# A change to a kernel

A Trainium2 kernel in raw Bass. Each change is traced through the code before it is run; then its result is given, and at the end why.

## The inputs

From the reference program:

~~~python
D_MODEL = 1024
BATCH = 1
SEQ = 256
DEPTH = 1
HEAD_DIM = 64
N_FOX_HEADS = 8
N_DSA_HEADS = 8
N_IDX_HEADS = 4
IDX_DIM = 64
TOPK_MAX = 256
Q_BLOCK = 128
N_BUCKETS = 32
MAX_DISTANCE = 128
D_FF = 4 * D_MODEL
EPS = 1e-6
FOX_W = N_FOX_HEADS * HEAD_DIM
DSA_W = N_DSA_HEADS * HEAD_DIM
SPLIT_SIZES = [
    FOX_W, FOX_W, FOX_W,
    N_FOX_HEADS,
    DSA_W, DSA_W, DSA_W,
    N_IDX_HEADS * IDX_DIM,
    IDX_DIM,
    N_IDX_HEADS,
    D_MODEL, D_MODEL,
]
D_IN = int(sum(SPLIT_SIZES))
SPLIT_POINTS = [int(v) for v in np.cumsum(SPLIT_SIZES)[:-1]]
DEPTH_2 = 2
CHUNK = 64
MEM_LEN = 256
N_A_LAYERS = DEPTH_2 // 2
N_B_LAYERS = DEPTH_2 - N_A_LAYERS
MEM_HEADS = 4
MEM_HEAD_DIM = 64
MEM_W = MEM_HEADS * MEM_HEAD_DIM
MAIN_W = D_MODEL - MEM_W
CONV_W = MAIN_W
CONV_K = 3
DIFF_HEAD_DIM = 64
DIFF_HEADS = MAIN_W // (2 * DIFF_HEAD_DIM)
DIFF_QK = DIFF_HEADS * DIFF_HEAD_DIM
ROPE_DIM = DIFF_HEAD_DIM // 4
ROPE_THETA = 500000.0
D_FF_2 = 4 * D_MODEL
SUBLN_EPS = 1e-5
def setup_inputs(seed=0):
    out = dict(first_inputs(seed))
    for name, value in second_inputs(seed + 1).items():
        if name != "x":
            out[name + "_2"] = value
    return out
def setup_inputs(seed=0):
    import zlib
    import numpy as np
    out = dict(_drawn_inputs(seed))
    spreads = {}
    factors = {'g_norm1': 3.106,
     'b_forget': 4.674,
     'g_norm2': 2.995,
     'norm_mlp_2': 4.221,
     'b_q_norm_2': 8.0,
     'b_lam_2': 3.909,
     'b_subln_2': 8.0,
     'kv_norm_2': 6.675,
     'k_norm_2': 8.0,
     'mem_norm_2': 8.0,
     'mem_q_norm_2': 8.0,
     'mem_k_norm_2': 8.0}
    for name, (base, spread) in spreads.items():
        noise = np.random.default_rng([zlib.crc32(name.encode()), seed]).standard_normal(out[name].shape)
        drawn = base * np.exp(spread * noise) if base else spread * noise
        out[name] = __import__('jax').numpy.asarray(drawn.astype(out[name].dtype))
    for name, factor in factors.items():
        out[name] = (out[name] * factor).astype(out[name].dtype)
    return out
~~~

## The kernel

This version passes the check below. Parts that the changes do not touch are left out, as marked.

~~~python
from contextlib import ExitStack
import numpy as np
import concourse.bass as bass
from concourse import mybir
F32 = mybir.dt.float32
F32R = mybir.dt.float32r
ALU = mybir.AluOpType
ACT = mybir.ActivationFunctionType
AX = mybir.AxisListType
P = 128
T = 256
TT = T // P
D = 1024
KT = D // P
HD = 64
HEADS = 8
# ... lines 17 to 24 left out
EPS = 1e-6
# ... lines 26 to 29 left out
C_QF, C_KF, C_VF, C_F = 0, 512, 1024, 1536
C_QD, C_KD, C_VD = 1544, 2056, 2568
C_QI, C_KI, C_WI = 3080, 3336, 3400
# ... lines 33 to 39 stand in the diff
MLP_LOOPS = 3
BODY = 8
ADA_UNITS = 24
ADA_FIRST = 8
# ... lines 44 to 53 left out
def plan_units(w):
    units = []
    def n_unit(name, src, col, user, pieces=None):
# ... lines 57 to 59 left out
    def k_unit(name, src, row, col, user=None):
        rows = src[row:row + 512, col:col + 512].rearrange("(k p) n -> p k n", p=P)
# ... lines 62 to 108 left out
    mlp("mlp2", w["w_up"][1], w["w_down"][1])
    return units
# ... lines 111 to 117 stand in the diff
        + [f"{what}{h - (what == 'oT')}" for h in range(1, DIFF_HEADS) for what in ("pv", "oT")] + ["oT5", "sum7"])
# ... lines 119 to 125 stand in the diff
G_FOX, G_DSA, G_M0, G_M1 = 0, 4, 8, 10
class Count:
# ... lines 128 to 141 left out
def host_tables():
    t = np.arange(P)
    ident = np.eye(P, dtype=np.float32)
# ... lines 145 to 150 left out
    half = 8
# ... lines 152 to 164 left out
    large = 16 + (np.log(np.maximum(n, 1).astype(np.float32) / np.float32(16)) / np.float32(np.log(8.0))
                  * np.float32(16)).astype(np.int32)
    bucket = np.where(n < 16, n, np.minimum(large, 31))
    buckets = np.zeros((33, 384), np.float32)
# ... lines 169 to 175 stand in the diff
    slot_of, value_of, slot_count = {}, {}, [0] * RING
    for i, (kind, n) in enumerate(loads):
        slot_count[i % RING] += 16 * (len(units[n][2]) if kind == "w" else 1)
        slot_of[kind, n], value_of[kind, n] = i % RING, slot_count[i % RING]
    assert all(slot_of["w", n] == n % RING for n in range(N_MLP0, N_UNITS))
    lin_bank, before, evac_value = [], [], []
    emptied, order = {"a": 0, "v": 0}, []
# ... lines 183 to 189 left out
    misc_no = {name: i for i, name in enumerate(MISC)}
    power_no = {name: i for i, name in enumerate(POWERS)}
    spread_no = {name: i for i, name in enumerate(SPREAD)}
# ... lines 193 to 199 left out
    with ctx:
        def sb(name, shape, dt=F32):
            return ctx.enter_context(nc.sbuf_tensor(name, shape, dt))
        def sem(name):
            return ctx.enter_context(nc.semaphore(name))
# ... lines 205 to 207 left out
        xT = sb("xT", [P, KT, T])
        h_hi = sb("h_hi", [P, KT, T], F32R)
        h_lo = sb("h_lo", [P, KT, T], F32R)
        u_hi = sb("u_hi", [P, KT, T], F32R)
        u_lo = sb("u_lo", [P, KT, T], F32R)
        fresh = sb("fresh", [P, 2, 512])
        qk = sb("qk", [P, 8, T])
        v_tok = sb("v_tok", [P, TT, 512])
        big = sb("big", [P, 16, T])
        head_bias = sb("head_bias", [P, HEADS, 384])
        idx = sb("idx", [P, 384])
        probs = sb("probs", [P, 2, 512])
        probsT = sb("probsT", [P, 2, 512])
        y_tok = sb("y_tok", [P, TT, 512])
# ... lines 222 to 228 stand in the diff
        ada_late = sb("ada_late", [P, 2, T])
        stat = sb("stat", [P, 96])
        top8 = sb("top8", [P, 2, 8])
        minus_half = sb("minus_half", [P, 1])
        rel = sb("rel", [P, 8])
        def flat(t, a, b):
# ... lines 235 to 245 stand in the diff
        lam_in = big[:, 9, :].rearrange("p (a d) -> p a d", a=4)
        diff_v = flat(big, 0, 6).rearrange("p (t n) -> p t n", t=TT)
        diff_q = big[:, 10:16, :]
        chunk_mask = head_bias[:, 4, :]
# ... lines 250 to 275 stand in the diff
        f_in, f_exp, f_ln, f_ready, sel_ready, f_bc, f_copied, fox_bias = (sem(s) for s in (
            "f_in", "f_exp", "f_ln", "f_ready", "sel_ready", "f_bc", "f_copied", "fox_bias"))
        idx_mm, idx_relu, idx_added, picked, dsa_bias = (sem(s) for s in (
            "idx_mm", "idx_relu", "idx_added", "picked", "dsa_bias"))
        score_mm, score_max, exp_done, turned, turned_copied, y_turned, y_copied = (sem(s) for s in (
            "score_mm", "score_max", "exp_done", "turned", "turned_copied", "y_turned", "y_copied"))
        branch_done, half_done = sem("branch_done"), sem("half_done")
# ... lines 283 to 289 stand in the diff
        block = ctx.enter_context(nc.Block())
        @block.sync
        def _(sp):
# ... lines 293 to 298 left out
            def slot_free(kind, n):
# ... lines 300 to 302 left out
                kind, m = loads[i]
                if kind == "w":
                    sp.wait_ge(lo_w, m + 1)
                elif m < ADA_FIRST:
                    sp.wait_ge(ada_used, m + 1)
                else:
                    sp.wait_ge(ada_part_sum, m - ADA_FIRST + 1)
            def load_unit(n):
                slot_free("w", n)
                for at, src in units[n][2]:
                    sp.dma_start(slot_view(n, at, src.shape[-1]), src).then_inc(raw_full[slot_of["w", n]], 16)
            def load_ada(a):
# ... lines 315 to 317 left out
                sp.dma_start(w_raw[:, s, :].rearrange("p (k n) -> p k n", k=KT), cols).then_inc(raw_full[s], 16)
# ... lines 319 to 321 left out
            def load_mlp(n0, up, down):
# ... lines 323 to 326 left out
                with sp.Fori(0, MLP_LOOPS) as turn:
                    for k in range(BODY):
# ... lines 329 to 333 left out
                        sp.wait_ge(lo_w, free)
# ... lines 335 to 337 left out
                        else:
                            c0 = 512 * (k % 2)
                            sp.dma_start(w_raw[:, n % RING, :].rearrange("p (j k n) -> p j k n", j=1, k=4),
                                         down_rows[:, bass.ds(at, 1), :, c0:c0 + 512]).then_inc(raw_full[n % RING], 16)
# ... lines 342 to 350 stand in the diff
            sp.dma_start(buckets[0:33, :], tables["buckets"]).then_inc(small_in, 16)
            load(("a", 3), ("w", 15))
            sp.wait_ge(misc_read, misc_no["row"] + 1)
            sp.dma_start(bass.AP(bias_dram.tensor, bias_dram.offset, [[P * SKEW, HEADS], [SKEW, P], [1, 384]]),
                         bias_row[0:HEADS, :].unsqueeze(1).to_broadcast([HEADS, P, 384])).then_inc(bias_out, 16)
            sp.wait_ge(bias_out, 16)
            sp.wait_ge(ada_ready, 1)
# ... lines 358 to 364 left out
            sp.dma_start(flat(big, 6, 9)[:, 0:2 * T + P], tables["rope"]).then_inc(late_in, 16)
            sp.dma_start(big[:, 9, :], vectors["b_lam"].partition_broadcast(P)).then_inc(late_in, 16)
            sp.dma_start(chunk_mask, tables["chunks"]).then_inc(late_in, 16)
# ... lines 368 to 377 stand in the diff
            def mm(dst, lhsT, rhs, start, stop):
                return pe.matmul(dst, lhsT, rhs, start=start, stop=stop, skip_group_check=True)
            def into_misc(name):
                if misc_no[name]:
                    pe.wait_ge(misc_read, misc_no[name])
            def start_unit(n, turn):
                pe.wait_ge(lo_w, n + 1 if turn is None else turn * BODY + (n + 1))
                if before[n]:
                    user, value = before[n]
                    pe.wait_ge(evac_a if user == "a" else evac_v, value if turn is None else turn * 4 + value)
            def product(n, hi, lo, first_tile=0, banks=None, start=True, turn=None, bank_order=False, job=None,
# ... lines 389 to 402 left out
                for at, (kt, nt, i) in enumerate(steps):
                    if job is not None and kt % 2 == 0 and nt == 0 and i != 2:
                        pair = (kt - tiles_first) % kts // 2
                        pe.wait_ge(fresh_lo if i == 1 else fresh_hi, job + pair + 1)
# ... lines 407 to 425 left out
            def ada_row_unit(a):
                slot = slot_of["a", a]
                tiles = w_raw[:, slot, :].rearrange("p (k n) -> p k n", k=KT)
                pe.wait_ge(raw_full[slot], value_of["a", a])
                if a % 2 == 0 and a:
                    pe.wait_ge(ada_copied, a // 2)
                for kt in range(KT):
                    last = mm(ps_ada[0:1, (a % 2) * T:(a % 2) * T + T], vec[:, V_C + kt:V_C + kt + 1], tiles[:, kt, :],
                              kt == 0 and a % 2 == 0, kt == KT - 1)
                last.then_inc(ada_used, 1)
            def ada_columns(a):
# ... lines 437 to 439 left out
                last.then_inc(ada_done, 1)
            def ada_unit(a):
                pe.wait_ge(ada_part_sum, a - ADA_FIRST + 1)
                if a == ADA_FIRST:
                    pe.wait_ge(ada_ready, 1)
                for nt in range(2):
                    last = mm(ps_ada[:, 2 * a + nt:2 * a + nt + 1], ada_late[:, a % 2, nt * P:nt * P + P], ones[:, 0:1],
                              True, True)
                last.then_inc(ada_done, 1)
# ... lines 449 to 455 stand in the diff
                                  q == 0 and i == 0 and tt == 0, q == 3 and i == 1)
                last.then_inc(misc_full if q == 3 else sq_used, 1)
            def spread_sum(s, bank):
                name = f"sum{s}"
                pe.wait_ge(root_ready, power_no[name] + 1)
                if bank is ps_ada:
                    pe.wait_ge(spread_read, spread_no[name])
                for tt in range(TT):
                    at = root_at[name] + tt
                    last = mm(bank[:, tt * P:tt * P + P], root[:, at:at + 1].to_broadcast([P, P]), ident, True, True)
                last.then_inc(spread_full, 1)
            def qk_squares(name, n):
                into_misc("qk." + name)
                pe.wait_ge(evac_a, evac_value[n])
# ... lines 470 to 473 left out
                last.then_inc(misc_full, 1)
            def spread_qk(name, bank):
                name = "qk." + name
                pe.wait_ge(root_ready, power_no[name] + 1)
                if bank is ps_ada:
                    pe.wait_ge(spread_read, spread_no[name])
# ... lines 480 to 490 left out
            def to_T(dst_banks, src, sem_done, wait_q=None):
                for q, dst in enumerate(dst_banks):
                    if wait_q:
                        wait_q(q)
                    for i in range(2):
                        for tt in range(TT):
                            c0 = (2 * q + i) * P
                            last = pe.transpose(dst[:, i * T + tt * P:i * T + tt * P + P], src[:, tt, c0:c0 + P], ident)
                    last.then_inc(sem_done, 1)
# ... lines 500 to 506 left out
            def attention(name, n_pairs, q_tile, k_tile, values, blocks, span, filler):
                scores(q_tile(0), k_tile(0), span)
                for g in range(n_pairs):
                    filler(g)
                    G = pairs.up() - 1
# ... lines 512 to 522 left out
                    for odd in range(2):
                        pe.wait_ge(turned_copied, 2 * G + odd + 1)
                        for tt in range(TT):
                            mine = [(s, c0) for t, s, c0 in blocks if t == tt]
                            for i, (s, c0) in enumerate(mine):
                                at = (2 * odd + tt) * HD
                                last = mm(ps_misc[:, at:at + HD], probsT[:, odd, c0:c0 + P], values(2 * g + odd, s),
# ... lines 530 to 558 stand in the diff
                ada_columns(a)
            product_tok(3, u_hi, u_lo)
            qk_squares("mem1", 2)
            for n in range(N_IDX, N_GF):
# ... lines 563 to 571 left out
                if n == 5:
                    into_misc("wi")
                    pe.wait_ge(evac_a, evac_value[4])
                    for tt in range(TT):
                        last = pe.transpose(ps_misc[:, tt * P:tt * P + P], f_raw[:, tt * P:tt * P + P], ident)
# ... lines 577 to 583 stand in the diff
                            last = mm(acc[h][:, c0:c1], qi[base:base + HD, h // 2, tt * P:tt * P + P],
                                      ki[base:base + HD, 0:c1 - c0], True, True)
# ... lines 586 to 594 left out
                if n == 9:
                    into_misc("row")
                    pe.wait_ge(small_in, 48)
                    mm(ps_misc[0:HEADS, 0:384], rel[0:33, :], buckets[0:33, :], True, True).then_inc(misc_full, 1)
# ... lines 599 to 603 left out
            pe.wait_ge(evac_a, evac_value[11])
# ... lines 605 to 608 left out
            pe.wait_ge(misc_read, misc_no["fox3"] + 1)
# ... lines 610 to 731 left out
            pe.wait_ge(fresh_ready, J_YM1 + 1)
            pe.wait_ge(evac_a, evac_value[N_V + 2])
            d_scores(0)
            for h in range(DIFF_HEADS):
# ... lines 736 to 752 left out
                last.then_inc(misc_full, 1)
# ... lines 754 to 756 left out
            for i in range(4):
                product(N_O1 + i, u_hi, u_lo, job=J_YM1 if i == 0 else None, tiles_first=6)
                if i >= 1:
# ... lines 760 to 776 stand in the diff
                ins.then_inc(chain_a, 1)
                act.wait_ge(chain_a, 1)
# ... lines 779 to 785 left out
            def split_w(n, turn=None):
                if n >= N_UNITS:
                    return
                at = lambda value, per: value if turn is None else turn * per + value
                slot = slot_of["w", n]
                act.wait_ge(raw_full[slot], at(value_of["w", n], 32))
                if n >= RING:
                    act.wait_ge(unit_done, at(n - RING + 1, BODY))
                act.activation(w_hi[:, n % RING, :], w_raw[:, slot, :], ACT.Copy).then_inc(hi_w, 1)
                if n in ada_after:
                    scale_ada(ada_after[n])
            def split_h(job, hi, tile, turn=None, free=None):
                at = lambda value, per: value if turn is None else turn * per + value
                act.wait_ge(fresh_ready, at(job + 1, 4))
                if free:
                    act.wait_ge(unit_done, at(free, BODY))
                act.activation(flat(hi, tile, tile + 2), fresh[:, job % 2, :], ACT.Copy).then_inc(fresh_hi, 1)
            def evac(n, dst, func=ACT.Copy, scale=1.0):
                act.wait_ge(unit_done, n + 1)
                act.activation(dst, lin[lin_bank[n]][:, :], func, scale=scale).then_inc(evac_a, 1)
            def evac_qk(name, n, dst):
# ... lines 807 to 809 left out
                if i >= 2:
                    act.wait_ge(misc_full, misc_no[QK_NORMS[i - 2]] + 1)
# ... lines 812 to 819 stand in the diff
                for q in range(4):
                    act.wait_ge(xt_ready, 4 * (s - 2) + q + 1)
                    square_pair(s, q, flat(xT, 2 * q, 2 * q + 2))
            def exps(G, span, from_bank=False):
                for odd in range(2):
# ... lines 825 to 828 left out
                    for tt, (c0, c1) in enumerate(span):
                        at = 2 * odd + tt
                        last = act.activation(probs[:, odd, c0:c1], (acc[odd] if from_bank else probs[:, odd, :])[:, c0:c1],
                                              ACT.Exp, bias=stat[:, S_NMAX + at:S_NMAX + at + 1],
                                              accum_out=stat[:, S_SUM + 4 * (G % 2) + at:S_SUM + 4 * (G % 2) + at + 1])
                    last.then_inc(exp_done, 1)
            def copy_turned(name, g, G, width):
                before_me = misc_no[f"{name}{g}"]
                for odd in range(2):
                    h = 2 * G + odd
                    act.wait_ge(turned, h + 1)
                    if g >= 1:
                        act.wait_ge(misc_full, before_me)
# ... lines 842 to 866 stand in the diff
            split_w(0)
# ... lines 868 to 889 stand in the diff
            split_w(5)
            evac(3, flat(mem_v[:, 1], 0, 2))
# ... lines 892 to 898 stand in the diff
            evac(5, v_tok[:, 0, :], scale=HD ** -0.5)
            act.wait_ge(f_in, 1)
            link(act.activation(f_low[64:64 + HEADS, :], f_low[64:64 + HEADS, :], ACT.Exp))
            act.activation(f_low[64:64 + HEADS, :], f_low[64:64 + HEADS, :], ACT.Ln, bias=1.0).then_inc(f_ln, 1)
            split_w(9)
            evac(6, flat(qk, 0, 2), scale=HD ** -0.5)
            act.wait_ge(misc_full, misc_no["qk.mem1"] + 1)
            for h in range(IDX_HEADS):
# ... lines 907 to 909 left out
                act.activation(probs[:, h % 2, 0:384], acc[h][:, 0:384], ACT.Relu).then_inc(idx_relu, 1)
# ... lines 911 to 914 left out
            for q in range(4):
                act.wait_ge(f_bc, 4)
                act.activation(head_bias[:, 2 * q:2 * q + 2, 128:384], acc[q][:, :].rearrange("p (h s) -> p h s", h=2),
                               ACT.Copy, scale=-1.0).then_inc(f_copied, 1)
            split_w(12)
            evac(9, flat(qk, 6, 8))
            for n in (10, 11):
# ... lines 922 to 924 left out
                act.activation(v_tok[:, :, c0:c0 + 256], lin[lin_bank[n]][:, :].rearrange("p (t c) -> p t c", t=TT),
                               ACT.Copy).then_inc(evac_a, 1)
# ... lines 927 to 967 left out
            def mlp(n0, job_u, ahead=AHEAD):
                def up_step(n, step, turn=None, first=0):
                    at = lambda value, per: value if turn is None else turn * per + value
                    job = job_u + 2 * step
# ... lines 972 to 1050 left out
            def d_exps(h):
                act.wait_ge(d_max, h + 1)
                for m in range(2):
                    p = head_bias[:, 2 * (h % 2) + m, :]
                    for tt, (c0, c1) in enumerate(CAUSAL_SPAN):
                        at = 4 * (h % 2) + 2 * m + tt
                        last = act.activation(p[:, c0:c1], p[:, c0:c1], ACT.Exp, bias=stat[:, S_DNMAX + at:S_DNMAX + at + 1],
                                              accum_out=stat[:, S_DSUM + at:S_DSUM + at + 1])
# ... lines 1059 to 1061 left out
            for h in range(DIFF_HEADS):
                act.wait_ge(d_turned, h + 1)
                if h >= 2:
                    act.wait_ge(misc_full, misc_no[f"pv{h - 2}"] + 1)
                act.activation(probsT[:, h % 2, 0:384], ps_ada[:, 0:384], ACT.Copy).then_inc(d_copied, 1)
# ... lines 1067 to 1077 left out
            for i in range(4):
                if i < 3:
                    split_w(N_O1 + i + AHEAD)
                act.wait_ge(xt_ready, 20 + i + 1)
                square_pair(7, i, flat(xT, 2 * i, 2 * i + 2))
# ... lines 1083 to 1093 stand in the diff
                pool.wait_ge(fresh_hi, job + 1 if turn is None else turn * 4 + (job + 1))
                pool.tensor_tensor(flat(lo, tile, tile + 2), fresh[:, job % 2, :], flat(hi, tile, tile + 2).bitcast(F32),
                                   ALU.subtract).then_inc(fresh_lo, 1)
            def power(name):
                pool.wait_ge(misc_read, misc_no[name] + 1)
                at, width = root_at[name], 2 if name.startswith("sum") else 8
                pool.tensor_tensor(root[:, at:at + width], root[:, at:at + width],
                                   minus_half[:, 0:1].to_broadcast([P, width]), ALU.pow).then_inc(root_ready, 1)
# ... lines 1102 to 1110 left out
            def link(ins):
                ins.then_inc(chain_g, 1)
                pool.wait_ge(chain_g, chain.up())
            def ada_unit(a):
                tiles = w_raw[:, slot_of["a", a], :].rearrange("p (k n) -> p k n", k=KT)
                pool.wait_ge(ada_scaled, a - ADA_FIRST + 1)
                for half in (4, 2):
                    link(pool.tensor_tensor(tiles[:, 0:half, :], tiles[:, 0:half, :], tiles[:, half:2 * half, :], ALU.add))
                if a >= ADA_FIRST + 2:
                    pool.wait_ge(ada_done, a - 1)
# ... lines 1121 to 1138 stand in the diff
            for a in range(ADA_FIRST, 14):
                ada_unit(a)
# ... lines 1141 to 1143 left out
            pool.tensor_tensor(head_bias[:, :, 2 * P:3 * P], head_bias[:, :, 2 * P:3 * P], mask, ALU.add).then_inc(fox_bias, 1)
# ... lines 1145 to 1150 left out
            pool.wait_ge(score_max, HEADS)
            pool.tensor_tensor(head_bias[:, :, 0:P], toeplitz[:, :, P:2 * P], idx[:, 0:P].unsqueeze(1).to_broadcast([P, HEADS, P]),
                               ALU.add)
            pool.tensor_tensor(head_bias[:, :, P:3 * P], toeplitz, idx[:, P:3 * P].unsqueeze(1).to_broadcast([P, HEADS, 2 * P]),
                               ALU.add).then_inc(dsa_bias, 1)
# ... lines 1156 to 1211 left out
        def _(dve):
            chain = Count()
            def link(ins):
                ins.then_inc(chain_v, 1)
                dve.wait_ge(chain_v, chain.up())
            def split_w(n, turn=None):
                if n >= N_UNITS:
                    return
                dve.wait_ge(hi_w, n + 1 if turn is None else turn * BODY + (n + 1))
                dve.tensor_tensor(w_lo[:, n % RING, :], w_raw[:, slot_of["w", n], :], w_hi[:, n % RING, :].bitcast(F32),
                                  ALU.subtract).then_inc(lo_w, 1)
            def from_misc(name):
                dve.wait_ge(misc_full, misc_no[name] + 1)
            def mean_square(name, eps=EPS):
                from_misc(name)
                width, count = (2, D) if name.startswith("sum") else (8, HD)
                dve.tensor_scalar(root[:, root_at[name]:root_at[name] + width], ps_misc[:, 0:width], 1.0 / count, eps,
                                  ALU.mult, ALU.add).then_inc(misc_read, 1)
            def fresh_slot(job):
# ... lines 1231 to 1242 stand in the diff
                        for i in range(2):
                            k = 2 * q + i
                            last = dve.tensor_scalar(dst[:, i * T:i * T + T], dst[:, i * T:i * T + T], shift[:, k:k + 1], None,
                                                     ALU.add)
                    last.then_inc(fresh_ready, 1)
            def rstd_read():
                dve.drain().then_inc(spread_read, 1)
            def qk_scale(name, dst, gain, bank):
                dve.wait_ge(spread_full, spread_no["qk." + name] + 1)
# ... lines 1252 to 1254 left out
            def rope_add(name, dst):
# ... lines 1256 to 1258 left out
                last.then_inc(misc_read, 1)
                dve.wait_ge(misc_read, misc_no["rope." + name] + 1)
                i = rope_no["rope." + name]
                dve.wait_ge(rope_cos, i + 1)
                dve.tensor_tensor(dst, rope_sin, rope_cosines[:, i % 2, :], ALU.add).then_inc(rope_done, 1)
# ... lines 1264 to 1281 left out
            def attended(name, g, G, y_free=None):
# ... lines 1283 to 1286 left out
                for odd in range(2):
                    for tt in range(TT):
                        at, c0 = 2 * odd + tt, (2 * g + odd) * HD
                        last = dve.tensor_scalar(y_tok[:, tt, c0:c0 + HD], ps_misc[:, at * HD:at * HD + HD],
                                                 stat[:, S_INV + at:S_INV + at + 1], None, ALU.mult)
                last.then_inc(misc_read, 1)
# ... lines 1293 to 1325 stand in the diff
            dve.wait_ge(ada_ready, 1)
# ... lines 1327 to 1333 stand in the diff
            split_w(5)
            split_w(6)
# ... lines 1336 to 1339 left out
            dve.wait_ge(evac_a, evac_value[4])
            dve.wait_ge(small_in, 48)
# ... lines 1342 to 1349 left out
            last.then_inc(misc_read, 1)
            dve.wait_ge(f_ln, 1)
            link(dve.scalar_tensor_tensor(out=z, in0=z, scalar=0.0, in1=low, op0=ALU.min, op1=ALU.subtract))
            dve.tensor_tensor_scan(f_cum[64:64 + HEADS, :], ones[64:64 + HEADS, 0:1].to_broadcast([HEADS, T]), z, 0.0,
                                   ALU.mult, ALU.add).then_inc(f_ready, 1)
            dve.wait_ge(f_ready, 1)
            split_w(9)
            for h in range(IDX_HEADS):
# ... lines 1358 to 1360 left out
                for tt, (c0, c1) in enumerate(CAUSAL_SPAN):
                    wi = stat[:, S_WI + 4 * tt + h:S_WI + 4 * tt + h + 1]
# ... lines 1363 to 1533 left out
            for i in range(3):
# ... lines 1535 to 1537 left out
                dst = fresh_slot(J_CONV + i)
# ... lines 1539 to 1652 left out
            def o_take(h):
                job = J_DIFF + h // 2
                from_misc(f"oT{h}")
                dst = fresh_slot(job)[:, (h % 2) * T:(h % 2) * T + T]
                dve.tensor_scalar(dst, ps_misc[:, 0:T], vec[:, V_SUBLN:V_SUBLN + 1], None, ALU.mult).then_inc(misc_read, 1)
                if h % 2:
                    dve.drain().then_inc(fresh_ready, 1)
# ... lines 1660 to 1678 left out
            dve.wait_ge(spread_full, spread_no["sum7"] + 1)
            normed(J_H7, vec[:, V_MLP + 8:V_MLP + 16], ps_ada)
            rstd_read()
            mlp(N_MLP2, J_MLP2, ahead=AHEAD - 1)
# ... lines 1683 to 1693 stand in the diff
    from concourse import mybir as _mybir
    from concourse.bass_utils import run_bass_kernel_spmd as _run
    nc = _bacc.Bacc("TRN2", target_bir_lowering=False, num_devices=1)
    arrays = {}
    def give(name, a):
# ... lines 1699 to 1710 stand in the diff
~~~

## The check

Each version is built for the chip and then run in the instruction-level simulator with its race detector on. The run must end, and the outputs must be finite and agree with the reference within bounds. A version can fail by a data race, a semaphore race, a deadlock, NaN or inf, wrong values, a read of memory that it has not written, or a refusal by the build. The simulator fills memory that was never written with NaN and refuses most reads of bytes that still belong to an earlier tile.

## Change 1, to the kernel above

~~~diff
--- before.py
+++ after.py
@@ -33,7 +33,7 @@
 C_GF, C_GD = 3404, 4428
 V_C, V_ADA, V_G1, V_G2, V_GF, V_MIX, V_MLP, V_KV, V_MEM = 0, 8, 56, 64, 72, 80, 96, 112, 120
 V_CONV, V_SUBLN, V_BQ, V_K, V_MQ, V_MK = 128, 146, 147, 148, 149, 151
-VEC_ROWS2 = 25
+V_COLUMNS = 153
 RING = 4
 AHEAD = 3
 FF_STEPS = FF // 512
@@ -111,7 +111,7 @@
 N_MEM, N_IDX, N_FOX, N_GF, N_DSA, N_GD, N_BR, N_OUT, N_MLP0 = 0, 4, 6, 12, 16, 22, 26, 30, 34
 N_QM0, N_CONV, N_O0, N_MLP1, N_K, N_Q, N_V, N_O1, N_MLP2 = 66, 67, 76, 80, 112, 115, 119, 122, 126
 N_UNITS = 158
-MISC = (["vec", "qk.mem0", "sum1", "qk.mem1", "wi", "row"] + [f"fox{g}" for g in range(4)]
+MISC = (["sum0", "sum1", "qk.mem0", "qk.mem1", "wi", "row"] + [f"fox{g}" for g in range(4)]
         + [f"dsa{g}" for g in range(4)] + ["sum2", "sum3", "sum4", "qk.qm0", "mem0.0", "mem0.1", "sum5", "sum6",
            "qk.k0", "qk.k1", "qk.k2", "rope.k0", "qk.qm1", "rope.k1", "qk.q0", "rope.k2", "qk.q1", "qk.q2", "rope.q0",
            "rope.q1", "mem1.0", "rope.q2", "mem1.1", "pv0"]
@@ -119,7 +119,7 @@
 POWERS = [m for m in MISC if m[:3] in ("sum", "qk.")]
 QK_NORMS = [m for m in MISC if m.startswith("qk.")]
 ROPES = [m for m in MISC if m.startswith("rope.")]
-SPREAD = ["sum1", "qk.mem0", "qk.mem1"] + [m for m in POWERS if m not in ("sum1", "qk.mem0", "qk.mem1")]
+SPREAD = POWERS
 J_MEM, J_H1, J_FOX, J_DSA, J_MERGED, J_H2, J_MLP0 = 0, 4, 8, 10, 12, 16, 20
 J_H4, J_YM0, J_CONV, J_H5, J_MLP1 = 36, 40, 41, 44, 48
 J_KV, J_MIX1, J_YM1, J_DIFF, J_H7, J_MLP2 = 64, 68, 72, 73, 76, 80
@@ -169,7 +169,7 @@
     buckets[bucket, np.arange(384)] = dist >= 0
     buckets[32] = np.where(dist >= 0, 0, MASKED)
     return {"consts": consts, "chunks": chunks, "rope": rope, "buckets": buckets}
-def two_blocks(nc, x, w, vectors, tables, out):
+def two_blocks(nc, x, mem, w, vectors, tables, out):
     units = plan_units(w)
     assert len(units) == N_UNITS
     loads = plan_loads()
@@ -222,7 +222,7 @@
         mem_k = sb("mem_k", [P, 2, 2, T])
         mem_v = sb("mem_v", [P, 2, TT, MEM_W])
         consts = sb("consts", [P, 4 * P])
-        vec = sb("vec", [P, 2 * P])
+        vec = sb("vec", [P, V_COLUMNS])
         ada = sb("ada", [P, 48])
         gs = sb("gs", [P, 2, KT])
         root = sb("root", [P, root_columns])
@@ -235,11 +235,9 @@
             return t[:, a:b, :].rearrange("p a n -> p (a n)")
         ident, ones, heads2, causal = (consts[:, i * P:i * P + P] for i in range(4))
         ada_row = flat(big, 0, 8)[0:1, :]
-        mem_tok = flat(qk, 0, 8).rearrange("p (t n) -> p t n", t=TT)
-        x_tok = flat(head_bias, 0, HEADS)[:, 0:TT * D].rearrange("p (t n) -> p t n", t=TT)
-        out_tok = x_tok
+        memT = qk
         qi, ki = v_tok[:, 0, :].rearrange("p (a n) -> p a n", a=2), v_tok[:, 1, 0:T]
-        f_cum, rows, f_raw, f_low = y_tok[:, 0, 0:T], y_tok[:, 0, T:2 * T], y_tok[:, 1, 0:T], y_tok[:, 1, T:2 * T]
+        f_cum, f_raw, f_low = y_tok[:, 0, 0:T], y_tok[:, 1, 0:T], y_tok[:, 1, T:2 * T]
         buckets, bias_row = probsT[:, 0, 0:384], probsT[:, 1, 0:384]
         toeplitz = big[:, 8:16, :]
         cosT, sinT, perm = big[:, 6, :], big[:, 7, :], big[:, 8, 0:P]
@@ -250,26 +248,24 @@
         rope_sin = flat(head_bias, 0, 2)[:, 0:2 * T]
         rope_cosines = flat(head_bias, 5, 8)[:, 0:4 * T].rearrange("p (a n) -> p a n", a=2)
         head_ones = heads2.rearrange("p (h d) -> p h d", d=HD)[:, :, 0]
-        S_MEM, S_WI, S_MAX, S_NMAX, S_SUM, S_INV, S_DOT, S_LAM, S_NLAM = 0, 8, 16, 20, 24, 32, 36, 38, 40
+        S_WI, S_MAX, S_NMAX, S_SUM, S_INV, S_DOT, S_LAM, S_NLAM = 8, 16, 20, 24, 32, 36, 38, 40
         S_DMAX, S_DNMAX, S_DSUM, S_DINV, S_OSS, S_ORSTD = 44, 52, 60, 68, 76, 80
         bank = [ctx.enter_context(nc.psum_tensor(f"bank{i}", [P, 512], F32)) for i in range(8)]
         lin, acc, ps_ada, ps_misc = bank[0:2], bank[2:6], bank[6], bank[7]
         SKEW = 384 + 1
         bias_dram = nc.dram_tensor("bias_rows", (HEADS, P * SKEW), F32, kind="Internal").ap()
         raw_full = [sem(f"raw_full{s}") for s in range(RING)]
-        consts_in, rows_in, mem_in, x_in, small_in = (sem(s) for s in (
-            "consts_in", "rows_in", "mem_in", "x_in", "small_in"))
+        consts_in, vec_in, x_in, small_in = (sem(s) for s in ("consts_in", "vec_in", "x_in", "small_in"))
+        mem_in = [sem(f"mem_in{i}") for i in range(2)]
         bias_out, bias_in, late_in, y_out = (sem(s) for s in ("bias_out", "bias_in", "late_in", "y_out"))
         hi_w, lo_w, unit_done, evac_a, evac_v = (sem(s) for s in ("hi_w", "lo_w", "unit_done", "evac_a", "evac_v"))
         fresh_ready, fresh_hi, fresh_lo = sem("fresh_ready"), sem("fresh_hi"), sem("fresh_lo")
         chain_v, chain_a, chain_g = sem("chain_v"), sem("chain_a"), sem("chain_g")
         misc_full, misc_read = sem("misc_full"), sem("misc_read")
-        filled, vec_ready = sem("filled"), sem("vec_ready")
-        mem_sq, mem_var, mem_rstd, mem_scaled, mem_turned = (sem(s) for s in (
-            "mem_sq", "mem_var", "mem_rstd", "mem_scaled", "mem_turned"))
+        vec_ready = sem("vec_ready")
         ada_used, ada_copied, ada_scaled, ada_part_sum = (sem(s) for s in (
             "ada_used", "ada_copied", "ada_scaled", "ada_part_sum"))
-        ada_done, ada_ready, x_turned = sem("ada_done"), sem("ada_ready"), sem("x_turned")
+        ada_done, ada_ready = sem("ada_done"), sem("ada_ready")
         xt_ready, sq_ready, sq_used, root_ready, spread_full, spread_read = (sem(s) for s in (
             "xt_ready", "sq_ready", "sq_used", "root_ready", "spread_full", "spread_read"))
         qk_normed, rope_cos, rope_done = (sem(s) for s in ("qk_normed", "rope_cos", "rope_done"))
@@ -283,7 +279,6 @@
         lam_dots, lam_exp = sem("lam_dots"), sem("lam_exp")
         d_score, d_max, d_exp, mixed, d_turned, d_copied, o_copied, o_sq, o_var, o_rstd, o_scaled = (sem(s) for s in (
             "d_score", "d_max", "d_exp", "mixed", "d_turned", "d_copied", "o_copied", "o_sq", "o_var", "o_rstd", "o_scaled"))
-        out_turned, out_copied = sem("out_turned"), sem("out_copied")
         CAUSAL_BLOCKS, CAUSAL_SPAN = [(0, 0, 0), (1, 0, 128), (1, 1, 256)], [(0, 128), (128, 384)]
         FULL_BLOCKS, FULL_SPAN = [(0, 0, 0), (0, 1, 128), (1, 0, 256), (1, 1, 384)], [(0, 256), (256, 512)]
         ada_after = {loads[i - 1][1]: a for i, (kind, a) in enumerate(loads) if kind == "a" and a >= ADA_FIRST}
@@ -342,9 +337,11 @@
                 for n in range(n0 + 30, n0 + 32):
                     load_unit(n)
             sp.dma_start(consts[:, :], tables["consts"]).then_inc(consts_in, 16)
-            sp.dma_start(mem_tok, vectors["mem"].rearrange("(t p) d -> p t d", p=P)).then_inc(mem_in, 16)
+            for half in range(2):
+                sp.dma_start(memT[:, 4 * half:4 * half + 4, :], mem[:, 4 * half:4 * half + 4, :]).then_inc(mem_in[half], 16)
+            sp.dma_start(vec[:, :], tables["vec"]).then_inc(vec_in, 16)
             load(("w", 0), ("a", 0))
-            sp.dma_start(x_tok, x.rearrange("(t p) d -> p t d", p=P)).then_inc(x_in, 16)
+            sp.dma_start(xT[:, :, :], x).then_inc(x_in, 16)
             load(("w", 1), ("w", 2))
             sp.dma_start(rel[0:32, :], vectors["rel_bias"].rearrange("(b h) -> b h", h=HEADS)).then_inc(small_in, 16)
             sp.dma_start(rel[64:64 + HEADS, 0:1], vectors["b_forget"].rearrange("(h o) -> h o", o=1)).then_inc(small_in, 16)
@@ -368,10 +365,10 @@
             for n in range(N_K, N_MLP2):
                 load_unit(n)
             load_mlp(N_MLP2, w["w_up"][1], w["w_down"][1])
-            for tt in range(TT):
-                sp.wait_ge(out_copied, 2 * tt + 2)
-                sp.dma_start(out.rearrange("(t p) d -> p t d", p=P)[:, tt, :], out_tok[:, tt, :]).then_inc(y_out, 16)
-            sp.wait_ge(y_out, 32)
+            for q in range(4):
+                sp.wait_ge(xt_ready, 24 + q + 1)
+                sp.dma_start(out[:, 2 * q:2 * q + 2, :], xT[:, 2 * q:2 * q + 2, :]).then_inc(y_out, 16)
+            sp.wait_ge(y_out, 64)
         @block.tensor
         def _(pe):
             pairs = Count()
@@ -449,7 +446,7 @@
             def add_squares(s, q):
                 if q == 0:
                     into_misc(f"sum{s}")
-                pe.wait_ge(sq_ready, 4 * (s - 1) + q + 1)
+                pe.wait_ge(sq_ready, 4 * s + q + 1)
                 for i in range(2):
                     for tt in range(TT):
                         last = mm(ps_misc[:, tt:tt + 1], probs[:, q % 2, i * T + tt * P:i * T + tt * P + P], ones[:, 0:1],
@@ -530,29 +527,21 @@
                                           i == 0, i == len(mine) - 1)
                     last.then_inc(misc_full, 1)
             pe.wait_ge(consts_in, 16)
-            pe.wait_ge(rows_in, 16 * 19)
-            pe.transpose(ps_misc[:, 0:P], rows[:, 0:P], ident)
-            pe.transpose(ps_misc[:, P:2 * P], rows[:, P:2 * P], ident).then_inc(misc_full, 1)
-            pe.wait_ge(mem_scaled, 2)
-            to_T(acc, mem_tok, mem_turned)
+            for q in range(4):
+                add_squares(0, q)
+            spread_sum(0, acc[0])
             pe.wait_ge(vec_ready, 1)
             product(0, u_hi, u_lo, job=J_MEM)
             ada_row_unit(0)
+            for q in range(4):
+                add_squares(1, q)
             product_tok(1, u_hi, u_lo)
             qk_squares("mem0", 0)
+            spread_sum(1, acc[3])
             ada_row_unit(1)
-            pe.wait_ge(x_in, 16)
-            to_T(acc, x_tok, x_turned, lambda q: pe.wait_ge(fresh_ready, q + 1))
             ada_row_unit(2)
-            add_squares(1, 0)
-            add_squares(1, 1)
             product(2, u_hi, u_lo)
-            add_squares(1, 2)
-            add_squares(1, 3)
-            for a in range(3, 6):
-                ada_row_unit(a)
-            spread_sum(1, acc[0])
-            for a in range(6, ADA_FIRST):
+            for a in range(3, ADA_FIRST):
                 ada_row_unit(a)
             pe.wait_ge(ada_copied, 4)
             for a in range(ADA_FIRST):
@@ -577,7 +566,7 @@
                     last.then_inc(misc_full, 1)
                 if n == 6:
                     pe.wait_ge(evac_a, evac_value[5])
-                    pe.wait_ge(spread_read, 3)
+                    pe.wait_ge(spread_read, 4)
                     for h in range(IDX_HEADS):
                         base = HD * (h % 2)
                         for tt, (c0, c1) in enumerate(CAUSAL_SPAN):
@@ -760,17 +749,6 @@
                     add_squares(7, i - 1)
             add_squares(7, 3)
             mlp(N_MLP2, 7, J_H7, J_MLP2)
-            for tt in range(TT):
-                for q in range(2):
-                    pe.wait_ge(xt_ready, 24 + 2 * q + 2)
-                    if tt == 1 and q == 0:
-                        pe.wait_ge(spread_read, len(SPREAD))
-                    if tt == 0 and q == 0:
-                        pe.wait_ge(evac_a, emptied["a"])
-                    dst = (lin[0], lin[1], ps_ada, ps_misc)[2 * tt + q]
-                    for i in range(4):
-                        last = pe.transpose(dst[:, i * P:i * P + P], xT[:, 4 * q + i, tt * P:tt * P + P], ident)
-                    last.then_inc(out_turned, 1)
         @block.scalar
         def _(act):
             def link(ins):
@@ -812,8 +790,8 @@
                 act.activation(probs[:, i % 2, :], lin[lin_bank[n]][:, :], ACT.Square).then_inc(evac_a, 1)
             def square_pair(s, q, src):
                 if q >= 2:
-                    act.wait_ge(sq_used, 3 * (s - 1) + q - 1)
-                elif s > 1:
+                    act.wait_ge(sq_used, 3 * s + q - 1)
+                elif s:
                     act.wait_ge(misc_full, misc_no[f"sum{s - 1}"] + 1)
                 act.activation(probs[:, q % 2, :], src, ACT.Square).then_inc(sq_ready, 1)
             def square_x(s):
@@ -842,25 +820,9 @@
                     act.activation(probsT[:, odd, 0:width], acc[2 + odd][:, 0:width], ACT.Copy).then_inc(turned_copied, 1)
             def sigmoid_unit(n, tile):
                 evac(n, flat(big, tile, tile + 2), ACT.Tanh, 0.5)
-            act.wait_ge(filled, 1)
-            at = 0
-            for name, count in (("c", 8), ("b_ada", 48), ("g_norm1", 8), ("g_norm2", 8), ("g_final", 8),
-                                ("norm_mix", 16), ("norm_mlp", 16), ("kv_norm", 8), ("mem_norm", 8)):
-                act.dma_start(rows[at:at + count, 0:P], vectors[name].rearrange("(r p) -> r p", p=P)).then_inc(rows_in, 16)
-                at += count
-            act.dma_start(rows[0:18, P:2 * P], vectors["a_conv"].rearrange("(r p) -> r p", p=P)).then_inc(rows_in, 16)
-            act.dma_start(rows[18:19, P:2 * P], vectors["b_subln"].rearrange("(r p) -> r p", p=P)).then_inc(rows_in, 16)
-            at = 19
-            for name, count in (("b_q_norm", 1), ("k_norm", 1), ("mem_q_norm", 2), ("mem_k_norm", 2)):
-                for side in range(2):
-                    act.dma_start(rows[at:at + count, P + HD * side:P + HD * side + HD],
-                                 vectors[name].rearrange("(r p) -> r p", p=HD)).then_inc(rows_in, 16)
-                at += count
-            act.wait_ge(mem_in, 16)
-            for tt in range(TT):
-                last = act.activation(flat(xT, 4 * tt, 4 * tt + 4), mem_tok[:, tt, :], ACT.Square,
-                                      accum_out=stat[:, S_MEM + tt:S_MEM + tt + 1])
-            last.then_inc(mem_sq, 1)
+            for q in range(4):
+                act.wait_ge(mem_in[q // 2], 16)
+                square_pair(0, q, flat(memT, 2 * q, 2 * q + 2))
             def copy_ada(i):
                 act.wait_ge(ada_used, 2 * i + 2)
                 act.activation(ada_row[:, 512 * i:512 * i + 512], ps_ada[0:1, :], ACT.Copy).then_inc(ada_copied, 1)
@@ -868,22 +830,18 @@
             for q in range(4):
                 split_h(J_MEM + q, u_hi, 2 * q)
             split_w(1)
+            act.wait_ge(x_in, 16)
+            for q in range(4):
+                square_pair(1, q, flat(xT, 2 * q, 2 * q + 2))
+            act.wait_ge(misc_full, misc_no["sum1"] + 1)
             evac_qk("mem0", 0, flat(mem_k[:, 0], 0, 2))
             evac(1, flat(mem_v[:, 0], 0, 2))
             copy_ada(0)
-            act.wait_ge(misc_full, misc_no["qk.mem0"] + 1)
-            act.wait_ge(mem_turned, 4)
-            for q in range(4):
-                act.wait_ge(x_turned, q + 1)
-                act.activation(flat(xT, 2 * q, 2 * q + 2), acc[q][:, :], ACT.Copy)
-                square_pair(1, q, acc[q][:, :])
-                if q == 1:
-                    split_w(2)
+            split_w(2)
             for i in range(1, 4):
                 copy_ada(i)
             split_w(3)
             split_w(4)
-            act.wait_ge(misc_full, misc_no["sum1"] + 1)
             evac_qk("mem1", 2, flat(mem_k[:, 1], 0, 2))
             for q in range(4):
                 split_h(J_H1 + q, h_hi, 2 * q)
@@ -892,7 +850,6 @@
             split_w(6)
             split_w(7)
             act.wait_ge(unit_done, 5)
-            act.wait_ge(misc_full, misc_no["vec"] + 1)
             act.activation(ki, lin[lin_bank[4]][:, 0:T], ACT.Copy)
             act.activation(f_raw, lin[lin_bank[4]][:, T:2 * T], ACT.Copy).then_inc(evac_a, 1)
             split_w(8)
@@ -1083,11 +1040,6 @@
             for q in range(4):
                 split_h(J_H7 + q, h_hi, 2 * q)
             mlp(N_MLP2, J_MLP2, AHEAD - 1)
-            for i in range(4):
-                act.wait_ge(out_turned, i + 1)
-                tt, q = i // 2, i % 2
-                act.activation(out_tok[:, tt, 512 * q:512 * q + 512], (lin[0], lin[1], ps_ada, ps_misc)[i][:, :], ACT.Copy)\
-                    .then_inc(out_copied, 1)
         @block.gpsimd
         def _(pool):
             def split_h(job, lo, hi, tile, turn=None):
@@ -1121,18 +1073,15 @@
                 pool.tensor_tensor(ada_late[:, a % 2, :], tiles[:, 0, :], tiles[:, 1, :], ALU.add).then_inc(ada_part_sum, 1)
             pool.memset(minus_half[:, :], -0.5)
             pool.memset(rel[:, :], 1.0)
-            pool.memset(rows, 0.0).then_inc(filled, 1)
             pool.memset(f_cum, 0.0)
-            pool.wait_ge(mem_var, 1)
-            pool.tensor_tensor(stat[:, S_MEM:S_MEM + 2], stat[:, S_MEM:S_MEM + 2], minus_half[:, 0:1].to_broadcast([P, 2]),
-                               ALU.pow).then_inc(mem_rstd, 1)
-            for q in range(4):
-                split_h(J_MEM + q, u_lo, u_hi, 2 * q)
-            power("qk.mem0")
-            pool.wait_ge(x_turned, 4)
+            pool.wait_ge(consts_in, 16)
             pool.tensor_copy(head_bias[:, :, 0:P], ident[:, 64:64 + HEADS].unsqueeze(2).to_broadcast([P, HEADS, P]))\
                 .then_inc(sel_ready, 1)
+            power("sum0")
+            for q in range(4):
+                split_h(J_MEM + q, u_lo, u_hi, 2 * q)
             power("sum1")
+            power("qk.mem0")
             for q in range(4):
                 split_h(J_H1 + q, h_lo, h_hi, 2 * q)
             power("qk.mem1")
@@ -1231,12 +1180,12 @@
                 if job >= 2:
                     dve.wait_ge(fresh_lo, job - 1)
                 return fresh[:, job % 2, :]
-            def normed(job, gains, rstd, shift=None):
+            def normed(job, gains, rstd, shift=None, src=xT):
                 for q in range(4):
                     dst = fresh_slot(job + q)
                     for i in range(2):
                         k = 2 * q + i
-                        last = dve.scalar_tensor_tensor(out=dst[:, i * T:i * T + T], in0=xT[:, k, :], scalar=gains[:, k:k + 1],
+                        last = dve.scalar_tensor_tensor(out=dst[:, i * T:i * T + T], in0=src[:, k, :], scalar=gains[:, k:k + 1],
                                                         in1=rstd[:, 0:T], op0=ALU.mult, op1=ALU.mult)
                     if shift is not None:
                         link(last)
@@ -1293,33 +1242,20 @@
             def y_copy(job, bank_no, y_no):
                 dve.wait_ge(y_turned, y_no)
                 dve.tensor_copy(fresh_slot(job), acc[bank_no][:, :]).then_inc(fresh_ready, 1)
-            from_misc("vec")
-            dve.tensor_copy(vec[:, :], ps_misc[:, 0:2 * P]).then_inc(misc_read, 1)
-            dve.wait_ge(misc_read, 1)
+            dve.wait_ge(vec_in, 16)
             dve.tensor_scalar(vec[:, V_BQ:V_BQ + 1], vec[:, V_BQ:V_BQ + 1], HD ** -0.5, None, ALU.mult)
             dve.tensor_scalar(vec[:, V_SUBLN:V_SUBLN + 1], vec[:, V_SUBLN:V_SUBLN + 1], 1.0 - LAM_INIT, None, ALU.mult)
             dve.tensor_scalar(vec[:, V_MQ:V_MQ + 2], vec[:, V_MQ:V_MQ + 2], HD ** -0.5, None, ALU.mult).then_inc(vec_ready, 1)
-            dve.wait_ge(mem_sq, 1)
-            dve.tensor_scalar(stat[:, S_MEM:S_MEM + 2], stat[:, S_MEM:S_MEM + 2], 1.0 / D, EPS, ALU.mult, ALU.add)\
-                .then_inc(mem_var, 1)
-            dve.wait_ge(mem_rstd, 1)
-            for tt in range(TT):
-                dve.tensor_scalar(mem_tok[:, tt, :], mem_tok[:, tt, :], stat[:, S_MEM + tt:S_MEM + tt + 1], None, ALU.mult)\
-                    .then_inc(mem_scaled, 1)
-            dve.wait_ge(vec_ready, 1)
+            mean_square("sum0")
+            dve.wait_ge(spread_full, spread_no["sum0"] + 1)
+            dve.wait_ge(mem_in[1], 16)
+            normed(J_MEM, vec[:, V_MEM:V_MEM + 8], acc[0], src=memT)
+            rstd_read()
             split_w(0)
-            for q in range(4):
-                dst = fresh_slot(J_MEM + q)
-                dve.wait_ge(mem_turned, q + 1)
-                for i in range(2):
-                    k = 2 * q + i
-                    last = dve.tensor_scalar(dst[:, i * T:i * T + T], acc[q][:, i * T:i * T + T], vec[:, V_MEM + k:V_MEM + k + 1],
-                                             None, ALU.mult)
-                last.then_inc(fresh_ready, 1)
             split_w(1)
+            mean_square("sum1")
             mean_square("qk.mem0")
             split_w(2)
-            mean_square("sum1")
             split_w(3)
             dve.wait_ge(ada_done, ADA_FIRST)
             dve.tensor_tensor(ada[:, 0:16], ps_ada[:, 0:16], vec[:, V_ADA:V_ADA + 16], ALU.add).then_inc(ada_ready, 1)
@@ -1327,7 +1263,7 @@
             link(dve.scalar_tensor_tensor(out=gs[:, 0, :], in0=ada[:, 8:16], scalar=1.0, in1=vec[:, V_G1:V_G1 + 8],
                                           op0=ALU.add, op1=ALU.mult))
             dve.wait_ge(spread_full, spread_no["sum1"] + 1)
-            normed(J_H1, gs[:, 0, :], acc[0], ada[:, 0:8])
+            normed(J_H1, gs[:, 0, :], acc[3], ada[:, 0:8])
             rstd_read()
             split_w(4)
             mean_square("qk.mem1")
@@ -1683,11 +1619,10 @@
 _WEIGHTS = {"w_ada": "w_ada", "w_in": "w_in", "w_branch_fox": "w_branch_fox", "w_branch_dsa": "w_branch_dsa",
             "w_out": "w_out", "w_mlp1": "w_mlp1", "w_mlp2": "w_mlp2", "a_w_in": "a_w_in_2", "b_w_q": "b_w_q_2",
             "w_kv": "w_kv_2", "w_mem_kv": "w_mem_kv_2", "w_o": "w_o_2", "w_up": "w_up_2", "w_down": "w_down_2"}
-_VECTORS = {"c": "c", "b_ada": "b_ada", "g_norm1": "g_norm1", "g_norm2": "g_norm2", "g_final": "g_final",
-            "norm_mix": "norm_mix_2", "norm_mlp": "norm_mlp_2", "kv_norm": "kv_norm_2", "mem_norm": "mem_norm_2",
-            "a_conv": "a_conv_2", "b_subln": "b_subln_2", "b_q_norm": "b_q_norm_2", "k_norm": "k_norm_2",
-            "mem_q_norm": "mem_q_norm_2", "mem_k_norm": "mem_k_norm_2", "rel_bias": "rel_bias",
-            "b_forget": "b_forget", "b_lam": "b_lam_2"}
+_VECTORS = {"rel_bias": "rel_bias", "b_forget": "b_forget", "b_lam": "b_lam_2"}
+_COLUMNS = ("c", "b_ada", "g_norm1", "g_norm2", "g_final", "norm_mix_2", "norm_mlp_2", "kv_norm_2", "mem_norm_2",
+            "a_conv_2", "b_subln_2")
+_HEAD_COLUMNS = ("b_q_norm_2", "k_norm_2", "mem_q_norm_2", "mem_k_norm_2")
 def kernel(**inputs):
     import numpy as _np
     import concourse.bacc as _bacc
@@ -1699,12 +1634,17 @@
         a = _np.ascontiguousarray(a)
         arrays[f"in_{name}"] = a
         return nc.dram_tensor(f"in_{name}", a.shape, _mybir.dt.from_np(a.dtype), kind="ExternalInput").ap()
-    x = give("x", _np.asarray(inputs["x"]).reshape(T, D))
+    def feature_major(a):
+        return _np.asarray(a).reshape(T, KT, P).transpose(2, 1, 0)
+    x = give("x", feature_major(inputs["x"]))
+    mem = give("mem", feature_major(inputs["mem_2"]))
     w = {name: give(name, inputs[key]) for name, key in _WEIGHTS.items()}
     vectors = {name: give(name, _np.asarray(inputs[key]).reshape(-1)) for name, key in _VECTORS.items()}
-    vectors["mem"] = give("mem", _np.asarray(inputs["mem_2"]).reshape(T, D))
     tables = {name: give(name, table) for name, table in host_tables().items()}
-    out = nc.dram_tensor("out_dram", (1, T, D), _mybir.dt.float32, kind="ExternalOutput").ap()
-    two_blocks(nc, x, w, vectors, tables, out.rearrange("b t d -> (b t) d"))
+    columns = [_np.asarray(inputs[key]).reshape(-1, P) for key in _COLUMNS]
+    columns += [_np.tile(_np.asarray(inputs[key]).reshape(-1, HD), (1, 2)) for key in _HEAD_COLUMNS]
+    tables["vec"] = give("vec", _np.concatenate(columns, 0).T)
+    out = nc.dram_tensor("out_dram", (P, KT, T), _mybir.dt.float32, kind="ExternalOutput").ap()
+    two_blocks(nc, x, mem, w, vectors, tables, out)
     r = _run(nc, [arrays], core_ids=[0])
-    return r.results[0]["out_dram"]
+    return r.results[0]["out_dram"].transpose(2, 1, 0).reshape(1, T, D)
~~~

### Trace

1. The hunks in order.
- `V_COLUMNS = 153` replaces `VEC_ROWS2`; `vec` shrinks to [P, 153].
- `MISC` starts "sum0", "sum1", "qk.mem0", "qk.mem1"; `SPREAD = POWERS`.
- `two_blocks` gains `mem`; `memT = qk`; `x_tok`, `mem_tok`, `rows` go.
- Semaphores: `vec_in`, `mem_in[0..1]` come; `filled`, `mem_*`, `x_turned`, `out_*` go.
- SP loads `memT` in halves, `vec` and `xT`, and stores from `xT`.
- PE: `sq_ready` index `4 * s + q + 1`; `add_squares(0)`, `spread_sum(0, acc[0])`, `add_squares(1)`, `spread_sum(1, acc[3])`; `spread_read` 4; transposes removed.
- ACT: new `square_pair` counts; squares of `memT` and `xT`; row DMAs and output copies removed.
- Pool: `memset(rows)` and the `mem_var` power removed; `consts_in` wait; new `power` order.
- DVE: `normed(src=)`, new prologue, `acc[3]` for `J_H1`.
- Host: feature-major layouts, `vec` table.

2. Indices. The first six names number 0..5 before and after, so "wi" (4) and later keep their values. `POWERS` grows by one: sum0=0, sum1=1, qk.mem0=2, qk.mem1=3. `spread_read` 4 counts the reads of those four, one more than the former 3. `root_at` and `root_columns` are left out. Host columns: 8+48+8+8+8+16+16+8+8 = 128, plus 18 gives 146 = `V_SUBLN`, plus 1+1+1+2+2 gives 153, matching `V_BQ` 147, `V_K` 148, `V_MQ` 149, `V_MK` 151.

3. Square counts. `sq_used` rises three times per sum. s=0: q=2 waits 1, q=3 waits 2. s=1: q=0 waits `misc_full` 1 (all sum0 matmuls done), q=2 waits 4, the increment of (1,0). s=7, q=3 waits 23, the increment of (7,1). PE waits `sq_ready` 1..4, then 5..8. Each slot of `probs` is rewritten only after its reader finished. `evac_qk("mem0")` writes `probs` after `misc_full` ≥ 2, the end of sum1.

4. Liveness. ACT squares memT; PE sums; DVE `mean_square("sum0")`; Pool `power("sum0")`; PE spreads; DVE `normed(J_MEM)`. Job 2 waits `fresh_lo` 1, which needs ACT's `split_h`; ACT reaches it after `split_w(0)`, which waits only on `raw_full`. PE `product(0)` needs `lo_w` 1 from DVE's `split_w(0)`, after `normed`. DVE `split_w(1)` needs `hi_w` 2, given before `x_in`. `qk_squares("mem0")` needs `misc_read` 2 and `evac_a`, both reachable; `spread_sum(1)` needs `root_ready` 2. ACT's `split_w(2)` follows `copy_ada(0)` (`ada_used` 2), given by `ada_row_unit(1)` before `product(2)`. No cycle shows; `load_ada` is partly left out.

5. Banks and aliases. `acc[0]` is read by `normed(J_MEM)` and next written in the printed lines behind `spread_read` 4; the banks of the mem `spread_qk` calls are left out. `qk` is overwritten by `evac(6)`, long after `fresh_ready` 4. The head_bias copy reads `ident` behind the new `consts_in` wait, and `x_tok` no longer occupies head_bias.

6. Data into DVE. `normed(src=memT)` waits `mem_in[1]` directly; `mem_in[0]` arrives through ACT's wait, `sq_ready`, `misc_full`. `xT` arrives through `x_in`, `sq_ready` 5.., `spread_full` 2. The store reads `xT[2q:2q+2]` behind `xt_ready` 25+q, the counts the removed transposes used (26, 28); `y_out` 64 equals four DMAs. `vec` for PE: `vec_ready` follows `vec_in`. DVE's removed `wait_ge(vec_ready, 1)`: `V_MEM` columns 120..127 are DMA-written only; the scaled columns are read after later self-waits such as `link`, which cover earlier DVE instructions in its FIFO.

7. Is `minus_half` ordered before its first read? Pool now runs `memset(minus_half)`, `memset(rel)`, `memset(f_cum)`, none with an increment, then waits `consts_in`, then the copy with `.then_inc(sel_ready, 1)`, then `power("sum0")`, which waits `misc_read` 1 and reads `minus_half[:, 0:1]`. Before the change a chain existed: `memset(rows).then_inc(filled, 1)` followed the first two memsets, ACT waited `filled`, then gave `mem_sq`, DVE gave `mem_var`, and Pool waited `mem_var` before its first power. That chain is removed.

8. Does `misc_read` 1 carry Pool's completion? It comes from DVE after `misc_full` 1, from PE after `sq_ready` 4 and `consts_in`, from ACT after `mem_in`. No link in this chain waits on a Pool increment. The only Pool increment so far is `sel_ready`, and Pool does not wait on it; its waiter is left out and cannot precede `add_squares(0)` in the printed PE start. So the write at `pool.memset(minus_half[:, :], -0.5)` and the read in `power("sum0")` are ordered by issue alone.

9. Is issue order enough on this engine? The Trainium skill, "GPSIMD Engine Reference", states that completion gates only what waits on the instruction's semaphore and does not hold back the next Pool instruction; the stale read it measured concerns partitions written by a different core. Here the write and the read both cover 128 partitions, each core on its own 16, so on silicon the bytes are likely in place. The kernel nevertheless guards Pool's dependent steps with `link` in `ada_unit`, also on own partitions, and the removed chain supplied such a semaphore for this very buffer. No semaphore remains between the write and the read.

10. `rel`. `pool.memset(rel[:, :], 1.0)` and SP's DMAs into `rel[0:32, :]` and `rel[64:72, 0:1]` write the same bytes. SP issues them after `load(("w", 1), ("w", 2))`. The loads are w0, a0, w1, w2 if `plan_loads` follows issue order: four slots of `RING` 4, so `slot_free` would need no wait, and nothing orders the DMA after the memset. That would hold before the change too, which disagrees with a passing kernel; lines 293 to 302 and 319 to 321 are left out and may hold the deciding wait. If the wait went through `lo_w` or `ada_used`, the former chain through `filled` ordered it; now `lo_w` 1 follows `fresh_lo` 2, a later Pool increment, which orders it again. This one is not decided by the printed lines.

11. `f_cum`. The memset precedes `fresh_lo`, which DVE waits on before the scan writes `f_cum[64:72]`; ordered.

12. Legality. `scalar_tensor_tensor` has one PSUM input (`rstd`) and SBUF operands at partition 0. DMAs are 128-partition with contiguous last dims (153 floats for `vec`). SBUF shrinks.

13. Weighing. Counts, layout and liveness hold. The one fault on the printed lines is the Pool write of `minus_half` and its read in `power("sum0")`, which lost its semaphore chain with `filled` and `mem_var`. It exists on every schedule and comes early. The values are probably right, but a race detector working from semaphores should flag it. A pass is possible if the intervening Pool instructions count as ordering. The forecast is a data race.

Verdict before the run: it fails with a data race (chance of passing: 36 in 100).

### Result

The version failed with a data race.

~~~text
RaceCondition: Single-core race (core 0)
READ(minus_half) without proper synchronization with prior op WRITE(minus_half) which is Pool instruction #5, but this READ is only synchronized with Pool instructions through #4.
Prior Instruction I-8516 :  PL Memset out=[dt.float32@minus_half_set:[[1, 128], [1, 1]]] mode=Const constant=3204448256 
Current Instruction I-8522 :  PL TensorTensor wait:S[misc_read]>=1 out=[dt.float32@root_set:[[96, 128], [1, 2]]] in=[dt.float32@root_set:[[96, 128], [1, 2]], dt.float32@minus_half_set:[[1, 128], [0, 2]]] op=AluOpType.pow  update:S[root_ready]++1
~~~

## Trying a fix

Steps 7 and 8 found this fault: WRITE #5 is the `minus_half` memset, the READ is `power("sum0")` behind `misc_read` 1, and the READ's coverage ends at #4. A repair must supply a Pool completion wait or an explicit drain; `link` on that memset does so directly.

~~~diff
--- before.py
+++ after.py
@@ -1072,5 +1072,5 @@
                     pool.wait_ge(ada_done, a - 1)
                 pool.tensor_tensor(ada_late[:, a % 2, :], tiles[:, 0, :], tiles[:, 1, :], ALU.add).then_inc(ada_part_sum, 1)
-            pool.memset(minus_half[:, :], -0.5)
+            link(pool.memset(minus_half[:, :], -0.5))
             pool.memset(rel[:, :], 1.0)
             pool.memset(f_cum, 0.0)
~~~

The memset now increments `chain_g` and Pool waits for that count before every later read of `minus_half`. Later `link` calls take their counts from the same `chain`, so they likely shift by one together; an absolute `chain_g` count in a left-out line would break. The memset waits on nothing, so no cycle arises. The remaining risk is a second fault that the early stop hid, such as the order of `rel` or a left-out spread bank. Chance of passing: 80 in 100.

The patched version passed the check.

The run confirms that the wait inside `link` supplies the order that the read of `minus_half` lacked; it does not show what silicon does, as the patched version was not run on a chip. "A repair must supply a Pool completion wait" is too narrow if it means a direct wait: before the change Pool waited on DVE's `mem_var`, which came after ACT's wait on Pool's `filled`. That later `link` counts shift together was a guess at left-out lines. The patch cures the fault; it also makes `memset(rel)` wait for that memset, which the fault does not need.

## Why change 1 failed

The message shows what the checker asks: a Pool read must be synchronized with the Pool write it depends on, and issue order alone does not count. Before the change the chain from `filled` through `mem_sq` to `mem_var` supplied that. The Trainium skill, "GPSIMD Engine Reference", reports stale reads where a different Q7 core wrote the partitions; here both operands start at partition 0 and span 128, so each core reads its own.

The trace in hindsight. Steps 7 and 8 decided it and hold. The result settles the doubt in step 13: intervening Pool instructions do not count as ordering for the checker.

Step 10 rested on left-out lines and guessed at `plan_loads`. Its list w0, a0, w1, w2 omits a1 and a2, yet the next call is `load(("a", 3), ("w", 15))`. That points to `load` covering a range, likely with more than four loads and so a `slot_free` wait ahead of the `rel` DMAs; the body of `load` is left out. The patched version leaves `memset(rel)` and SP's DMAs into `rel` unchanged and raised no race there.

Steps 2, 4 and 5 rested in part on left-out lines (`root_at`, `load_ada`, the `spread_qk` banks); the simulator pass is consistent with them. Step 9's remark on silicon was not tested on a chip. Step 6 gives 26 and 28 as the counts that the removed transposes used; the store also waits for 25 and 27, which they did not use.

To carry over. When a change removes a block of semaphore increments and waits, check which dependent accesses were ordered only through that chain, between engines and also on one engine, such as a Pool memset of a constant and its first read. For such a read after a write the race detector does not accept Pool issue order in its place.
